# A change to a kernel

A Trainium2 kernel in raw Bass. Each change is traced through the code before it is run; then its result is given, and at the end why.

## The inputs

From the reference program:

~~~python
D_MODEL = 2048
BATCH = 1
SEQ = 256
DEPTH = 2
HEAD_DIM = 128
ATTN_WIDTH = D_MODEL // 2
N_HEADS_A = ATTN_WIDTH // HEAD_DIM
IDX_HEADS = 16
IDX_DIM = 64
INDEX_TOPK = 256
Q_BLOCK = 128
REL_BUCKETS = 32
REL_MAX_DIST = 128
CONV_CH = D_MODEL // 2
CONV_WIDTH = 31
POOL_WINDOWS = (2, 4, 8, 16)
POOL_GROUPS = len(POOL_WINDOWS)
POOL_CH = D_MODEL // POOL_GROUPS
N_GROUPS = 4
EXPERTS_PER_GROUP = 4
N_EXPERTS = N_GROUPS * EXPERTS_PER_GROUP
EXPERT_FF = D_MODEL // 4
INNER_TOPK = 2
IN_SPLITS = (ATTN_WIDTH, HEAD_DIM, HEAD_DIM, IDX_HEADS * IDX_DIM, IDX_DIM, IDX_HEADS, 2 * CONV_CH)
IN_WIDTH = sum(IN_SPLITS)
MIX_WIDTH = ATTN_WIDTH + CONV_CH
N_EVEN = (DEPTH + 1) // 2
N_ODD = DEPTH // 2
NORM_EPS = 1e-6
kernel_name = "dsa_conformer_pool_hmoe_hybrid"
_drawn_inputs = setup_inputs
def setup_inputs(seed: int = 0) -> dict:
    key = jax.random.key(seed)
    ks = jax.random.split(key, 24)
    def nrm(k, shape, scale):
        return jax.random.normal(k, shape, jnp.float32) * scale
    def gain(k, shape):
        return 1.0 + 0.05 * jax.random.normal(k, shape, jnp.float32)
    return {
        "x": nrm(ks[0], (BATCH, SEQ, D_MODEL), 1.0),
        "rel_bias": nrm(ks[1], (REL_BUCKETS, N_HEADS_A), 0.5),
        "mix_norm_e": gain(ks[2], (N_EVEN, D_MODEL)),
        "w_in_e": nrm(ks[3], (N_EVEN, D_MODEL, IN_WIDTH), D_MODEL ** -0.5),
        "q_norm_e": gain(ks[4], (N_EVEN, HEAD_DIM)),
        "k_norm_e": gain(ks[5], (N_EVEN, HEAD_DIM)),
        "conv_w_e": nrm(ks[6], (N_EVEN, CONV_WIDTH, CONV_CH), CONV_WIDTH ** -0.5),
        "conv_b_e": nrm(ks[7], (N_EVEN, CONV_CH), 0.02),
        "conv_ln_g_e": gain(ks[8], (N_EVEN, CONV_CH)),
        "conv_ln_b_e": nrm(ks[9], (N_EVEN, CONV_CH), 0.02),
        "w_out_e": nrm(ks[10], (N_EVEN, MIX_WIDTH, D_MODEL), MIX_WIDTH ** -0.5),
        "mix_norm_o": gain(ks[11], (N_ODD, D_MODEL)),
        "pool_w_o": nrm(ks[12], (N_ODD, POOL_GROUPS, POOL_CH, POOL_CH), POOL_CH ** -0.5),
        "pool_scale_o": gain(ks[13], (N_ODD, D_MODEL)),
        "ffn_norm": gain(ks[14], (DEPTH, D_MODEL)),
        "router_group_w": nrm(ks[15], (DEPTH, D_MODEL, N_GROUPS), D_MODEL ** -0.5),
        "router_group_b": nrm(ks[16], (DEPTH, N_GROUPS), 0.01),
        "router_expert_w": nrm(ks[17], (DEPTH, D_MODEL, N_EXPERTS), D_MODEL ** -0.5),
        "router_expert_b": nrm(ks[18], (DEPTH, N_EXPERTS), 0.01),
        "w_gate": nrm(ks[19], (DEPTH, N_EXPERTS, D_MODEL, EXPERT_FF), D_MODEL ** -0.5),
        "w_up": nrm(ks[20], (DEPTH, N_EXPERTS, D_MODEL, EXPERT_FF), D_MODEL ** -0.5),
        "w_down": nrm(ks[21], (DEPTH, N_EXPERTS, EXPERT_FF, D_MODEL), EXPERT_FF ** -0.5),
    }
def setup_inputs(seed=0):
    import zlib
    import numpy as np
    out = dict(_drawn_inputs(seed))
    spreads = {}
    factors = {'q_norm_e': 2.822,
     'k_norm_e': 2.755,
     'conv_ln_b_e': 3.107,
     'router_group_b': 3.613,
     'router_expert_b': 4.706}
    for name, (base, spread) in spreads.items():
        noise = np.random.default_rng([zlib.crc32(name.encode()), seed]).standard_normal(out[name].shape)
        drawn = base * np.exp(spread * noise) if base else spread * noise
        out[name] = __import__('jax').numpy.asarray(drawn.astype(out[name].dtype))
    for name, factor in factors.items():
        out[name] = (out[name] * factor).astype(out[name].dtype)
    return out
~~~

## The kernel

This version passes the check below. Parts that the changes do not touch are left out, as marked.

~~~python
from contextlib import ExitStack
import numpy as np
import concourse.bass as bass
from concourse import mybir
ALU = mybir.AluOpType
ACT = mybir.ActivationFunctionType
F32 = mybir.dt.float32
I32 = mybir.dt.int32
F32R = mybir.dt.float32r
X = mybir.AxisListType.X
P = 128
D = 2048
SEQ = 256
NT = SEQ // P
KC = D // P
# ... lines 16 to 20 left out
CC = CCH // P
PAD = TAPS - 1
WINDOWS = (2, 4, 8, 16)
NG, EPG = 4, 4
NE = NG * EPG
FF = 512
FC = FF // P
# ... lines 28 to 36 left out
KVW = 256
IKW = 80
RING = 8
BLK = 4 * 512
HALF = BLK // 2
# ... lines 42 to 51 stand in the diff
V_ROWS = 3 * CC + 2
CW_ROWS = TAPS * CC
CW_HALF = CW_ROWS // 2
# ... lines 55 to 66 left out
JOBS = mixer0_jobs()
JOB_AT = {name: i for i, (name, _) in enumerate(JOBS)}
BANKS = dict(JOBS)
# ... lines 70 to 75 left out
def owner_before(name, bank):
    before = [n for n, banks in JOBS[:JOB_AT[name]] if bank in banks]
# ... lines 78 to 83 left out
def build(nc, a):
    x_in, out = a["x"], a["out"]
    ctx = ExitStack()
    with ctx:
        def sb(name, shape, dt=F32):
            return ctx.enter_context(nc.sbuf_tensor(name, shape, dt))
        def sem(name):
            return ctx.enter_context(nc.semaphore(name))
        x_sb = sb("x_sb", [P, NT, D])
        xn = sb("xn", [P, NT * D])
        split_hi = sb("split_hi", [P, SPLITS, HALF], F32R)
# ... lines 95 to 101 stand in the diff
        router_b = sb("router_b", [P, 20])
        ones = sb("ones", [P, P])
        sumsq = sb("sumsq", [P, 4, NT])
        part_sq = sb("part_sq", [P, 4, NT, 4])
        meansq = sb("meansq", [P, 4, NT])
# ... lines 107 to 118 stand in the diff
        def cut(at, *shape):
            n = int(np.prod(shape))
            assert at + n <= WORK, (at, n)
            flat = work[:, at:at + n]
            if len(shape) == 2:
                flat = flat.rearrange("p (a b) -> p a b", b=shape[1])
            if len(shape) == 3:
                flat = flat.rearrange("p (a b c) -> p a b c", b=shape[1], c=shape[2])
            return flat, at + n
        STAGES = 3
        GAIN_AT = CC * (PAD + SEQ) + CC * SEQ
# ... lines 130 to 164 left out
        def cat_cut(at, a, b):
            return [cat[:, at + i * a * b:at + (i + 1) * a * b].rearrange("p (a b) -> p a b", b=b) for i in range(2)]
        hT = cat_cut(0, KC, SEQ)
        convT = cat_cut(0, CC, SEQ)
# ... lines 169 to 186 stand in the diff
        oneh, o3 = cut(o3, NT, NG)
        sel1, o3 = cut(o3, NT, NG)
        sel2, o3 = cut(o3, NT, NG)
        t4a, o3 = cut(o3, NT, NG)
        t4b, o3 = cut(o3, NT, NG)
        el, o3 = cut(o3, NT, EPG)
        ex_g, o3 = cut(o3, NT, NG)
        ex_e, o3 = cut(o3, NT, EPG)
        wgt, o3 = cut(o3, NT, EPG)
        prod, o3 = cut(o3, NT, NE)
        comb, o3 = cut(o3, NT, NPASS * EPG)
        rank_in, o3 = cut(o3, NT, NPASS)
# ... lines 199 to 210 stand in the diff
        CONV_TAPS = CC * TAPS
        router_in = sem("router_in")
# ... lines 213 to 282 left out
        moe = []
        for l in range(2):
            moe.append({n: sem(f"{n}_{l}") for n in (
# ... lines 286 to 292 stand in the diff
        def in_block(kq, col, n):
            return lambda slot: [(ring[:, slot, 0:4 * n].rearrange("p (k n) -> p k n", k=4),
                                  w_in[:, 4 * kq:4 * kq + 4, col:col + n])]
        def kvi_block(kq):
            def parts(slot):
                out = []
                for h in range(2):
                    rows = slice(4 * kq + 2 * h, 4 * kq + 2 * h + 2)
                    both = ring[:, slot, h * HALF:h * HALF + 2 * (KVW + IKW)].rearrange("p (k n) -> p k n", k=2)
# ... lines 302 to 309 left out
        for col in (GA0, GG0, K0, IQ0, IQ0 + 512, GA0 + 512, GG0 + 512, Q0, Q0 + 512):
            mixer_blocks += [kvi_block(kq) if col == K0 else in_block(kq, col, 512) for kq in range(4)]
        DIRECT0 = len(mixer_blocks)
        for half in (0, 2):
# ... lines 314 to 328 left out
        def raw_half(slot, half, n=HALF):
# ... lines 330 to 335 left out
        def unit_done(eng, l, p, e, kind):
            eng.wait_ge(moe[l]["used"], p * (2 * PASS_BLOCKS) + (8 * (UNITS.index((e, kind)) + 1) + SPLITS))
# ... lines 338 to 366 left out
        def _(sp):
# ... lines 368 to 393 left out
            def stream_round(l, base):
                split = moe[l]["lo"]
# ... lines 396 to 407 left out
            for l in range(2):
                for j in range(RING):
# ... lines 410 to 412 left out
                    elif owner < POOL0:
                        sp.wait_ge(moe[0]["lo"], splits_more + 2 * (owner - MOE0[0] + 1))
# ... lines 415 to 418 left out
                sp.wait_ge(moe[l]["route_done"], 1)
                more = sp.value_load(npass_i[0:1, 2 * l + 1:2 * l + 2], min_val=0, max_val=NG)
                with sp.If(more > 0):
                    for j in range(RING):
                        sp.wait_ge(moe[l]["lo"], 2 * (ROUND + j - RING + 1))
                        load_moe(l, 0, j)
                    stream_round(l, ROUND)
                if l == 0:
                    splits_more = more * (2 * PASS_BLOCKS)
                    for g in range(NG):
                        sp.wait_ge(moe[0]["lo"], splits_more + 2 * (ROUND - RING + g + 1))
# ... lines 430 to 432 left out
                else:
                    for i in range(8):
                        t, b = i // 4, i % 4
                        sp.wait_ge(moe[1]["x_moved"], more * 8 + (8 * (NG - 1) + i + 2))
                        cols = slice(b * 512, (b + 1) * 512)
                        sp.dma_start(out[0, t * P:(t + 1) * P, cols], x_sb[:, t, cols]).then_inc(x_stored, 16)
            sp.wait_ge(x_stored, 16 * 8)
        @block.gpsimd
        def _(pool):
# ... lines 442 to 448 left out
            def head_root(n, dst, tmp, src, width):
                nc.gpsimd.tensor_scalar(tmp, src, 1.0 / HD, EPS, ALU.mult, ALU.add).then_inc(head_ms, 1)
                pool.wait_ge(head_ms, n + 1)
                nc.gpsimd.tensor_tensor(dst, tmp, minus_half[:, 0:width], ALU.pow).then_inc(head_rs, 1)
# ... lines 453 to 456 left out
            for i in range(2):
                for t in range(NT):
                    pool.wait_ge(hsq_done, NT * i + t + 1)
                    heads = slice(4 * i, 4 * i + 4)
# ... lines 461 to 481 stand in the diff
                return nc.scalar.activation(out, in_, ACT.Copy, scale=scale)
            act.dma_start(const_sb[:], a["const"]).then_inc(ident_in, 16)
# ... lines 484 to 494 left out
            at = [0]
            def split_to(end):
                for u in range(at[0], end):
# ... lines 498 to 502 left out
                    copy(split_hi[:, u % SPLITS, 0:n], raw_half(b % RING, u % 2, n)).then_inc(mixer_hi, 1)
# ... lines 504 to 523 left out
            copy(cw_sb[:], ps[:, 2, 64:64 + CW_ROWS], 0.5).then_inc(vec_out, 1)
            act.wait_ge(vec_done, 2)
            copy(bias_row, ps[0:HEADS, 3, :]).then_inc(vec_out, 1)
# ... lines 527 to 600 left out
            for i in range(6):
                wait_job(f"pT{i}")
                dst = pT0[:, i * 512:(i + 1) * 512] if i < 2 else pT1[:, (i - 2) // 2, (i % 2) * 512:(i % 2) * 512 + 512]
                copy(dst, ps[:, BANKS[f"pT{i}"][0], :]).then_inc(pT_out, 1)
# ... lines 605 to 609 left out
            for h in range(2):
                act.wait_ge(ln_step, 2 + h)
                half = slice(4 * h, 4 * h + 4)
                nc.scalar.activation(vsq[:, half, :], conv[:, half, :], ACT.Square).then_inc(squared, 1)
            split_past("q1", 4)
            def hi_of_conv(j):
                act.wait_ge(conv_done, j + 1)
                copy(convT[0][:, 2 * j:2 * j + 2, :], conv[:, 2 * j:2 * j + 2, :]).then_inc(conv_hi, 1)
# ... lines 618 to 631 left out
            def moe_act(l):
# ... lines 633 to 644 left out
                def split(p, first, last):
                    for u in range(first, last):
                        if u % 2 == 0:
                            act.wait_ge(m["in"][moe_slot(l, u // 2)],
                                        p * (16 * PASS_BLOCKS // RING) + 16 * (u // 2 // RING + 1))
                        act.wait_ge(m["used"], p * (2 * PASS_BLOCKS) + (u + 1))
                        copy(split_hi[:, u % SPLITS, :], raw_half(moe_slot(l, u // 2), u % 2)).then_inc(m["hi"], 1)
                split(0, 0, 4)
                act.wait_ge(m["exp_in"], 1)
# ... lines 654 to 665 stand in the diff
                    act.dma_start(band, a["band"]).then_inc(band_in, 16)
                    load_router(act, 1)
                def y_hi():
# ... lines 669 to 677 stand in the diff
                            .then_inc(m["th_gate_done"], 1)
                    if not first_pass:
                        split(p, 0, 4)
# ... lines 681 to 694 stand in the diff
                    copy(pickT[:], ps[:, BANK_T, 0:NT * P].rearrange("p (t s) -> p t s", t=NT))
                    copy(comb_slot, ps[:, BANK_T, NT * P:NT * P + EPG]).then_inc(m["misc_out"], 1)
                    for e in range(1, EPG):
                        gate = 8 * UNITS.index((e, "g"))
                        split(p, 19 if e == 1 else gate - 4, gate + 10)
                        turned(e - 1)
                        split(p, gate + 10, gate + 12)
# ... lines 702 to 713 stand in the diff
                one_pass(0, True)
                with act.Fori(1, n) as p:
# ... lines 716 to 724 left out
            for u in range(2 * NG):
                if u == SPLITS:
                    for i in range(8):
                        act.wait_ge(dT_done, i + 1)
                        copy(dT[0][:, 2 * i:2 * i + 2, :], ps[:, i, :].rearrange("p (c s) -> p c s", c=2)).then_inc(pooled_hi, 1)
# ... lines 730 to 733 left out
                copy(split_hi[:, u % SPLITS, :], raw_half((POOL0 + u // 2) % RING, u % 2)).then_inc(pool_hi, 1)
            moe_act(1)
        @block.vector
        def _(dve):
            tt = nc.vector.tensor_tensor
            ts = nc.vector.tensor_scalar
            stt = nc.vector.scalar_tensor_tensor
            nc.vector.memset(minus_half[:], -0.5)
            nc.vector.memset(ones[:], 1.0).then_inc(set_up, 1)
# ... lines 743 to 746 left out
            def norm(i, permuted):
                dve.wait_ge(sq_done, 8 * (i + 1))
                nc.vector.tensor_reduce(sumsq[:, i, :], part_sq[:, i], X, ALU.add).then_inc(sum_done, 1)
# ... lines 750 to 754 left out
                for n in range(4):
                    t, h = (n // 2, n % 2) if permuted else (n % 2, n // 2)
# ... lines 757 to 763 stand in the diff
                        dst, src, by = dst[:, half], src[:, half], by[:, half]
                    stt(out=dst, in0=src, scalar=rstd[:, i, t:t + 1], in1=by, op0=ALU.mult, op1=ALU.mult).then_inc(xn_done, 1)
            def low(dst, full, hi):
                return tt(dst, full, hi.bitcast(F32), ALU.subtract)
            def split_channels():
                for q in range(8):
                    t, kq = q // 4, q % 4
                    at = (slice(None), slice(4 * kq, 4 * kq + 4), slice(t * P, (t + 1) * P))
                    dve.wait_ge(normed_hi, q + 1)
                    low(hT[1][at], ps[:, q, :].rearrange("p (k s) -> p k s", k=4), hT[0][at]).then_inc(xT_out, 1)
# ... lines 774 to 784 left out
            at = [0, 0]
            taps_open = [0]
            def convolve(more):
                end = min(at[1] + more, taps_open[0])
                for n in range(at[1], end):
# ... lines 790 to 794 left out
                    else:
                        dve.wait_ge(conv_step, n - 1)
                        stt(out=conv[:, c, :], in0=uT[:, c, w:w + SEQ], scalar=tap, in1=conv[:, c, :],
                            op0=ALU.mult, op1=ALU.add).then_inc(conv_step, 1)
# ... lines 799 to 895 left out
            for t, (flat, lg) in enumerate(((flat0, logits0), (flat1, bias_sb))):
                wait_job(f"lg{t}")
                first, end = BANKS[f"lg{t}"][0], BANKS[f"lg{t}"][-1] + 1
# ... lines 899 to 909 left out
            def add_x(n, t, bank):
                cols = x_sb[:, t, n * 512:(n + 1) * 512]
# ... lines 912 to 923 left out
            for h in range(2):
                half = conv[:, 4 * h:4 * h + 4, :]
# ... lines 926 to 933 left out
            def scale_conv(j):
                if j == 0:
                    wait_job("rstd")
                two = conv[:, 2 * j:2 * j + 2, :]
                tt(two, two, ps[:, BANKS["rstd"][0], 0:SEQ].unsqueeze(1).to_broadcast([P, 2, SEQ]), ALU.mult).then_inc(ln_step, 1)
            def silu(j):
                dve.wait_ge(th_conv_done, j + 1)
                two = conv[:, 2 * j:2 * j + 2, :]
                stt(out=two, in0=th_conv[:, 2 * j:2 * j + 2, :], scalar=1.0, in1=two, op0=ALU.add, op1=ALU.mult) \
                    .then_inc(conv_done, 1)
            def lo_of_conv(j):
                dve.wait_ge(conv_hi, j + 1)
                two = slice(2 * j, 2 * j + 2)
                low(convT[1][:, two, :], conv[:, two, :], convT[0][:, two, :]).then_inc(conv_lo, 1)
# ... lines 948 to 964 left out
            def moe_dve(l):
# ... lines 966 to 970 left out
                def split(p, first, last):
                    for u in range(first, last):
                        dve.wait_ge(m["hi"], p * (2 * PASS_BLOCKS) + (u + 1))
                        low(split_lo[:, u % SPLITS, :], raw_half(moe_slot(l, u // 2), u % 2), split_hi[:, u % SPLITS, :]) \
                            .then_inc(m["lo"], 1)
                split(0, 0, 4)
                steps = [0]
                def chain(ins):
                    steps[0] += 1
                    ins.then_inc(m["route_step"], 1)
                    dve.wait_ge(m["route_step"], steps[0])
# ... lines 982 to 987 left out
                col = lambda i: stat[:, i, :].unsqueeze(2)
# ... lines 989 to 994 left out
                chain(tt(oneh, glog, col(0).to_broadcast([P, NT, NG]), ALU.subtract))
                tick_off().then_inc(m["exp_in"], 1)
                dve.wait_ge(m["exp_out"], 1)
# ... lines 998 to 1017 stand in the diff
                chain(tt(el, el, col(3).to_broadcast([P, NT, EPG]), ALU.subtract))
                tick_off().then_inc(m["exp_in"], 1)
                chain(tt(sel1, sel1, sel2, ALU.add))
# ... lines 1021 to 1024 left out
                chain(tt(col(6), col(6), col(2), ALU.mult))
                chain(tt(wgt, wgt, col(6).to_broadcast([P, NT, EPG]), ALU.mult))
                chain(ts(wgt, wgt, 0.5, None, ALU.mult))
# ... lines 1028 to 1034 stand in the diff
                chain(nc.vector.tensor_copy(npass_i[:, 2 * l + 1:2 * l + 2], cnt[:, 1:2]))
                chain(ts(cnt[:, 2:3], cnt[:, 1:2], float(NG), None, ALU.add))
                chain(nc.vector.tensor_copy(npass_i[:, 2 * l:2 * l + 1], cnt[:, 2:3]))
                nc.vector.tensor_copy(comb_now, comb[:, :, 0:EPG])
                tick_off().then_inc(m["x_moved"], 1)
                tick_off().then_inc(m["route_done"], 1)
# ... lines 1041 to 1053 stand in the diff
                    low(y[1][:, cols], ps[:, BANK_Y + b, :], y[0][:, cols]).then_inc(m["y_lo"], 1)
                def add_y(p, i):
                    t, b = i // 4, i % 4
# ... lines 1057 to 1065 stand in the diff
                            op0=ALU.add, op1=ALU.mult).then_inc(m["gated_done"], 1)
                    def times_up(e):
                        dve.wait_ge(m["gated_done"], p * EPG + (e + 1))
                        dve.wait_ge(m["misc_out"], p + 1)
                        unit_done(dve, l, p, e, "u")
                        by_j = lambda t: t.rearrange("p (j k) -> p j k", k=FC)
                        stt(out=act.rearrange("p (k j) -> p j k", k=FC), in0=by_j(gated[:, e % 2, :]),
                            scalar=comb_slot[:, e:e + 1], in1=by_j(ps[:, 2, :]), op0=ALU.mult, op1=ALU.mult) \
# ... lines 1074 to 1089 stand in the diff
                        split(p, at + 4, at + 10)
                        turned_lo(e - 1)
                        split(p, at + 10, at + 12)
                        if e == 1:
                            dve.wait_ge(m["misc_done"], p + 1)
                            pick_tokens(p + 1)
                        split(p, at + 12, at + 13)
                        gate(e)
# ... lines 1098 to 1111 stand in the diff
                with dve.Fori(1, n) as p:
                    one_pass(p)
                for b in range(4):
                    y_lo(more + (NG - 1), b)
                dve.wait_ge(m["x_moved"], more * 8 + (8 * (NG - 1) + 1))
# ... lines 1117 to 1131 left out
            for i in range(8):
# ... lines 1133 to 1138 left out
                tt(mixed[:, i % 2, :], ps[:, i, :], scale_bc[:, g * 512:(g + 1) * 512], ALU.mult).then_inc(mix_step, 1)
                dve.wait_ge(mix_step, 2 * i + 1)
                cols = x_sb[:, t, g * 512:(g + 1) * 512]
                tt(cols, mixed[:, i % 2, :], cols, ALU.add).then_inc(mix_step, 1)
            moe_dve(1)
        @block.tensor
        def _(pe):
            mm = nc.tensor.matmul
            def turn(dst, src, n=P):
                return nc.tensor.transpose(dst, src, ident[0:n, 0:n])
            pe.wait_ge(ident_in, 16)
            pe.wait_ge(set_up, 1)
            def turn_vectors():
# ... lines 1152 to 1156 left out
                mm(ps[0:HEADS, 3, :], rel_sb, one_hot, start=True, stop=True).then_inc(vec_done, 1)
            def turn_x(i, n):
                for q in range(8):
                    t, kq = q // 4, q % 4
# ... lines 1161 to 1167 stand in the diff
                for b in BANKS[name]:
                    if (owner := owner_before(name, b)) is not None:
                        signal, count = emptied(owner)
                        pe.wait_ge(signal, count)
            def product(out, stationary, moving, start, stop, **how):
                (sh, sl), (mh, ml) = stationary, moving
                mm(out, sh, mh, start=start, stop=False, **how)
                mm(out, sh, ml, start=False, stop=False, **how)
                return mm(out, sl, mh, start=False, stop=stop, **how)
            def pick_parts(parts, *index):
                return [part[index] for part in parts]
            ALL = slice(None)
# ... lines 1180 to 1187 left out
            def channels_job(name, between=lambda q: None):
                start_job(name)
                for q in range(8):
                    between(q)
                    w = next_unit(2, 512)
                    for k in range(2):
                        first, end = q == 0 and k == 0, q == 7 and k == 1
# ... lines 1195 to 1373 left out
            def moe_pe(l):
                m = moe[l]
                pe.sem_inc(m["used"], SPLITS)
                turn_x(1 if l == 0 else 3, 1 + l)
                pe.wait_ge(router_in, 16 * 4 * (l + 1))
                for t in range(NT):
                    for k in range(KC):
                        last = mm(ps[:, 2, 32 * t:32 * t + 20], hT32[:, k, t * P:(t + 1) * P], router_w[:, k, :],
# ... lines 1382 to 1413 stand in the diff
                    last.then_inc(m["scattered"], 1)
                def one_pass(p, first_pass=False):
                    unit_no = [0]
                    def weights(k, n):
                        u = unit_no[0]
# ... lines 1419 to 1427 stand in the diff
                            last.then_inc(m["used"], 1)
                            between(q)
                    def turn_act(e):
                        pe.wait_ge(m["act_done"], p * EPG + (e + 1))
                        if e == 0:
                            pe.wait_ge(m["misc_out"], p + 1)
# ... lines 1434 to 1470 stand in the diff
                n = pe.value_load(npass_i[0:1, 2 * l:2 * l + 1], min_val=NG, max_val=2 * NG)
                one_pass(0, True)
# ... lines 1473 to 1479 stand in the diff
                if c % 8 == 0:
                    pe.wait_ge(xn_done, 4 * 2 + 2 * (c // 8) + 2)
                bank, off, g = c // 2, (c % 2) * SEQ, c // 4
# ... lines 1483 to 1498 left out
                    last.then_inc(mix_done, 1)
            moe_pe(1)
# ... lines 1501 to 1507 stand in the diff
    const = np.concatenate([np.eye(P, dtype=np.float32), before, slots, causal, prio, np.eye(P, dtype=np.float32)[::-1]], axis=1)
    dist = np.maximum(255 - np.arange(512), 0)
# ... lines 1510 to 1533 left out
~~~

## The check

Each version is built for the chip and then run in the instruction-level simulator with its race detector on. The run must end, and the outputs must be finite and agree with the reference within bounds. A version can fail by a data race, a semaphore race, a deadlock, NaN or inf, wrong values, a read of memory that it has not written, or a refusal by the build. The simulator fills memory that was never written with NaN and refuses most reads of bytes that still belong to an earlier tile.

## Change 1, to the kernel above

~~~diff
--- before.py
+++ after.py
@@ -42,10 +42,10 @@
 SPLITS = 4
 ROUND = NG * EPG * 12
 PASS_BLOCKS = EPG * 12
-UNITS = [(0, "g"), (0, "u"), (1, "g"), (0, "d"), (1, "u"), (2, "g"), (1, "d"), (2, "u"), (3, "g"), (2, "d"),
-         (3, "u"), (3, "d")]
+UNITS = [(0, "g"), (0, "u"), (1, "g"), (0, "d"), (1, "u"), (2, "g"), (1, "d"), (2, "u"), (3, "g"), (3, "u"),
+         (2, "d"), (3, "d")]
 BANK_U, BANK_T, BANK_Y = 2, 3, 4
-GATHER_BANK = (0, 1, 0, 1)
+GATHER_BANK = (0, 1, 4, 5, 6, 7, 0, 1)
 SCATTER_AT = (1, 3, 5, 7, 9, 11, 13, 14)
 NPASS = 2 * NG + 1
 V_CB, V_LG, V_LB, V_QN, V_KN = 0, CC, 2 * CC, 3 * CC, 3 * CC + 1
@@ -95,7 +95,7 @@
         split_lo = sb("split_lo", [P, SPLITS, HALF], F32R)
         cat = sb("cat", [P, 4 * D], F32R)
         ring = sb("ring", [P, RING, BLK])
-        const_sb = sb("const_sb", [P, 4 * P + SEQ + 8])
+        const_sb = sb("const_sb", [P, 5 * P + SEQ + 8])
         vec_sb = sb("vec_sb", [P, V_ROWS])
         cw_sb = sb("cw_sb", [P, CW_ROWS])
         router_w = sb("router_w", [P, KC, 20])
@@ -107,12 +107,13 @@
         rstd = sb("rstd", [P, 4, NT])
         minus_half = sb("minus_half", [P, 8])
         tick = sb("tick", [P, 24])
-        upside = const_sb[:, 3 * P + SEQ + 8:]
         ident = const_sb[:, 0:P]
         before = const_sb[:, P:2 * P]
-        slot_no = const_sb[:, 2 * P:3 * P]
-        causal = const_sb[:, 3 * P:3 * P + SEQ]
-        prio = const_sb[:, 3 * P + SEQ:3 * P + SEQ + 4]
+        slot_no = const_sb[:, 2 * P:4 * P]
+        causal = const_sb[:, 4 * P:4 * P + SEQ]
+        prio = const_sb[:, 4 * P + SEQ:4 * P + SEQ + 4]
+        upside = const_sb[:, 4 * P + SEQ + 8:]
+        sorted_x = xn[:].rearrange("p (k s) -> p k s", k=KC)
         pickT = sb("pickT", [P, NT, P], F32R)
         WORK = 9968
         work = sb("work", [P, WORK])
@@ -169,18 +170,17 @@
         attnT = xn[:, NT * HEADS * HD:].rearrange("p (h s) -> p h s", h=HEADS)
         dT = cat_cut(0, KC, SEQ)
         hgT = cat_cut(0, KC, P)
-        actT = cat_cut(2 * D, FC, P)
+        actT = [cat_cut(2 * D + i * 2 * FF, FC, P) for i in range(2)]
         y = [cat[:, (2 + i) * D:(3 + i) * D] for i in range(2)]
         scale_bc = gain
         next_gain, o2 = cut(0, D)
         mixed, o2 = cut(o2, 2, 512)
         band, _ = cut(GAIN_AT + D + STAGES * 512, NT, 4 * SEQ)
         hT32, _ = cut(0, KC, SEQ)
-        stage, end = cut(GAIN_AT + D, STAGES, 512)
         th_gate, o3 = cut(0, 2, 512)
         gated, o3 = cut(o3, 2, 512)
         act, o3 = cut(o3, 512)
-        pick, o3 = cut(o3, NT, P)
+        pick, o3 = cut(o3, NT, 2 * P)
         comb_now, o3 = cut(o3, NT, EPG)
         comb_slot, o3 = cut(o3, EPG)
         lgt, o3 = cut(o3, NT, 20)
@@ -199,12 +199,16 @@
         gmax, o3 = cut(o3, NT, 1)
         stat, o3 = cut(o3, 8, NT)
         cnt, o3 = cut(o3, NG)
+        lower, o3 = cut(o3, NT, NG)
+        late, o3 = cut(o3, NT, 1)
+        window, o3 = cut(o3, NPASS)
         assert o3 <= GAIN_AT
         vec_rows = conv.rearrange("p a b -> p (a b)")[:, 0:3 * P].rearrange("p (a b) -> p a b", a=3)
         one_hot = conv.rearrange("p a b -> p (a b)")[0:BUCKETS, 512:1024]
         rel_sb = conv.rearrange("p a b -> p (a b)")[0:BUCKETS, 1024:1024 + HEADS]
         bias_row = conv.rearrange("p a b -> p (a b)")[0:HEADS, 1536:2048]
         npass_i = sb("npass_i", [P, 4], I32)
+        window_i = sb("window_i", [P, 2 * NPASS], I32)
         ps = ctx.enter_context(nc.psum_tensor("ps", [P, 8, 512], F32))
         bias_dram = nc.dram_tensor("bias_dram", [HEADS, 512], F32, kind="Internal").ap()
         CHUNK_PAIRS = ((0, 1), (2, 3), (4, 5), (6, 7))
@@ -286,7 +290,7 @@
                 "router_done", "route_step", "exp_out", "exp_in", "rank_done", "route_done", "pick_ready", "gathered", "gather_out",
                 "rank_in", "misc_done", "misc_out", "th_gate_done", "gated_done", "act_done",
                 "actT_done", "actT_out", "slots_hi",
-                "actT_hi", "staged", "y_hi", "y_lo", "scattered", "x_moved", "hi", "lo", "used")})
+                "actT_hi", "sorted_out", "y_hi", "y_lo", "scattered", "x_moved", "hi", "lo", "used")})
             moe[l]["in"] = [sem(f"moe_in{l}_{s}") for s in range(RING)]
         w_in = a["w_in_e"][0].rearrange("(p k) n -> p k n", k=KC)
         w_out = a["w_out_e"][0].rearrange("(c p) n -> p c n", p=P)
@@ -461,21 +465,9 @@
                     head_root(1 + NT * i + t, hrs[:, t, heads], hms[:, t, heads], hsq[:, t, heads], 4)
             pool.wait_ge(ln_step, 4)
             nc.gpsimd.tensor_tensor(rstd_conv, rvar, minus_half[:, 0:NT], ALU.pow).then_inc(ln_pool, 1)
-            def add_passes(l):
-                m = moe[l]
-                pool.wait_ge(m["route_done"], 1)
-                n = pool.value_load(npass_i[0:1, 2 * l:2 * l + 1], min_val=NG, max_val=2 * NG)
-                with pool.Fori(1, n) as p:
-                    for i in range(8):
-                        t, b = i // 4, i % 4
-                        pool.wait_ge(m["staged"], (p - 1) * 8 + (i + 1))
-                        cols = x_sb[:, t, b * 512:(b + 1) * 512]
-                        nc.gpsimd.tensor_tensor(cols, stage[:, i % STAGES, :], cols, ALU.add).then_inc(m["x_moved"], 1)
             root(1)
-            add_passes(0)
             root(2)
             root(3)
-            add_passes(1)
         @block.scalar
         def _(act):
             def copy(out, in_, scale=1.0):
@@ -654,12 +646,16 @@
                 nc.scalar.activation(ex_g, oneh, ACT.Exp).then_inc(m["exp_out"], 1)
                 act.wait_ge(m["exp_in"], 2)
                 nc.scalar.activation(ex_e, el, ACT.Exp).then_inc(m["exp_out"], 1)
-                def slots_hi(p, q):
-                    act.wait_ge(m["gathered"], p * 4 + (q + 1))
-                    copy(hgT[0][:, 4 * q:4 * q + 4, :], ps[:, GATHER_BANK[q], :].rearrange("p (k s) -> p k s", k=4)) \
-                        .then_inc(m["slots_hi"], 1)
-                for q in range(4):
-                    slots_hi(0, q)
+                def slots_hi(p, q, w):
+                    if q == 0:
+                        unit_done(act, l, p - 1, EPG - 1, "u")
+                    copy(hgT[0][:, 4 * q:4 * q + 4, :], sorted_x[:, 4 * q:4 * q + 4, bass.ds(w, P)]).then_inc(m["slots_hi"], 1)
+                for i in range(8):
+                    act.wait_ge(m["gathered"], i + 1)
+                    two = slice(2 * i, 2 * i + 2)
+                    both = ps[:, GATHER_BANK[i], :].rearrange("p (k s) -> p k s", k=2)
+                    copy(sorted_x[:, two, :], both).then_inc(m["sorted_out"], 1)
+                    copy(hgT[0][:, two, :], both[:, :, 0:P]).then_inc(m["slots_hi"], 1)
                 act.wait_ge(m["route_done"], 1)
                 if l == 0:
                     load_gain(2, a["mix_norm_o"])
@@ -669,9 +665,10 @@
                     for b in range(4):
                         copy(y[0][:, b * 512:(b + 1) * 512], ps[:, BANK_Y + b, :]).then_inc(m["y_hi"], 1)
                 def one_pass(p, first_pass=False):
+                    w = act.value_load(window_i[0:1, bass.ds(p + (l * NPASS + 1), 1)], min_val=0, max_val=P)
                     def turned(e):
                         act.wait_ge(m["actT_done"], p * EPG + (e + 1))
-                        copy(actT[0], ps[:, BANK_T, :].rearrange("p (k s) -> p k s", k=FC)).then_inc(m["actT_hi"], 1)
+                        copy(actT[e % 2][0], ps[:, BANK_T, :].rearrange("p (k s) -> p k s", k=FC)).then_inc(m["actT_hi"], 1)
                     def tanh(e):
                         unit_done(act, l, p, e, "g")
                         nc.scalar.activation(th_gate[:, e % 2, :], ps[:, e % 2, :], ACT.Tanh, scale=0.5) \
@@ -681,14 +678,6 @@
                         y_hi()
                     for u in range(4, 19):
                         split(p, u, u + 1)
-                        if not first_pass and u - 3 in SCATTER_AT:
-                            i = SCATTER_AT.index(u - 3)
-                            act.wait_ge(m["scattered"], (p - 1) * 8 + (i + 1))
-                            if i == 0:
-                                act.wait_ge(m["x_moved"], (p - 1) * 8 + 1)
-                            if i >= STAGES:
-                                act.wait_ge(m["x_moved"], (p - 1) * 8 + (i - STAGES + 2))
-                            copy(stage[:, i % STAGES, :], ps[:, BANK_Y + i % 4, :]).then_inc(m["staged"], 1)
                         if u == 10:
                             tanh(0)
                     act.wait_ge(m["misc_done"], p + 1)
@@ -702,12 +691,16 @@
                         tanh(e)
                         if e < EPG - 1:
                             split(p, gate + 12, gate + 20)
-                    split(p, gate + 12, 92)
-                    for q in range(3):
-                        slots_hi(p + 1, q)
+                    split(p, gate + 12, 84)
+                    slots_hi(p + 1, 0, w)
+                    split(p, 84, 88)
                     turned(EPG - 1)
+                    split(p, 88, 90)
+                    slots_hi(p + 1, 1, w)
+                    split(p, 90, 92)
+                    slots_hi(p + 1, 2, w)
                     split(p, 92, 94)
-                    slots_hi(p + 1, 3)
+                    slots_hi(p + 1, 3, w)
                     split(p, 94, 96)
                 more = act.value_load(npass_i[0:1, 2 * l + 1:2 * l + 2], min_val=0, max_val=NG)
                 n = act.value_load(npass_i[0:1, 2 * l:2 * l + 1], min_val=NG, max_val=2 * NG)
@@ -757,7 +750,7 @@
                     dst, src, by = xn[:, t * D:(t + 1) * D], x_sb[:, t, :], next_gain if i == 3 else gain
                     if permuted:
                         half = slice(8 * h, 8 * h + 8)
-                        dst = dst.rearrange("p (k j) -> p k j", k=KC)[:, half, :]
+                        dst = sorted_x[:, half, t * P:(t + 1) * P]
                         src, by = [z.rearrange("p (j k) -> p k j", k=KC)[:, half, :] for z in (src, by)]
                     else:
                         half = slice(h * D // 2, (h + 1) * D // 2)
@@ -998,20 +991,29 @@
                 chain(nc.vector.tensor_reduce(col(1), ex_g, X, ALU.add))
                 chain(nc.vector.reciprocal(col(2), col(1)))
                 first_max(oneh, glog, col(0))
+                chain(tt(lower, prio.unsqueeze(1).to_broadcast([P, NT, NG]), gmax.to_broadcast([P, NT, NG]), ALU.is_lt))
                 tick_off().then_inc(m["rank_in"], 1)
                 p4 = prod.rearrange("p t (g e) -> p t g e", g=NG)
                 chain(tt(p4, lgt[:, :, NG:20].rearrange("p t (g e) -> p t g e", g=NG),
                          oneh.unsqueeze(3).to_broadcast([P, NT, NG, EPG]), ALU.mult))
                 chain(nc.vector.tensor_reduce(el, prod.rearrange("p t (g e) -> p t e g", g=NG), X, ALU.add))
                 dve.wait_ge(m["rank_done"], 1)
-                rank = ps[:, BANK_T, 0:16].rearrange("p (t c) -> p t c", t=NT)[:, :, 0:NG]
-                chain(stt(out=rank_in[:, :, 0:NG], in0=rank, scalar=1.0, in1=oneh, op0=ALU.add, op1=ALU.mult))
-                chain(ts(rank_in[:, :, NG:2 * NG], rank_in[:, :, 0:NG], -1.0 - P, None, ALU.add))
-                chain(ts(rank_in[:, :, 0:NG], rank_in[:, :, 0:NG], -1.0, None, ALU.add))
+                place = ps[:, BANK_T, 0:16].rearrange("p (t c) -> p t c", t=NT)[:, :, 0:NG]
+                chain(tt(t4b, place, oneh, ALU.mult))
+                chain(nc.vector.tensor_reduce(col(7), t4b, X, ALU.add))
+                for t in range(NT):
+                    last = ts(pick[:, t, :], slot_no, stat[:, 7, t:t + 1], None, ALU.is_equal)
+                last.then_inc(m["pick_ready"], 1)
+                rank = ps[:, BANK_T, 32:48].rearrange("p (t c) -> p t c", t=NT)[:, :, 0:NG]
+                chain(stt(out=t4a, in0=rank, scalar=float(P), in1=oneh, op0=ALU.is_ge, op1=ALU.mult))
+                chain(nc.vector.tensor_reduce(late, t4a, X, ALU.max))
+                nc.vector.memset(window[:, NG:], float(P))
+                chain(ts(window[:, 0:NG], ps[:, BANK_T, 24:24 + NG], float(P), None, ALU.min))
+                for t in range(NT):
+                    ts(rank_in[:, t, 0:NG], window[:, 0:NG], -1.0, stat[:, 7, t:t + 1], ALU.mult, ALU.add)
+                ts(rank_in[:, :, NG:2 * NG], col(7).to_broadcast([P, NT, NG]), -float(P), None, ALU.add)
                 nc.vector.memset(rank_in[:, :, 2 * NG:], -1.0)
-                for t in range(NT):
-                    last = ts(pick[:, t, :], slot_no, rank_in[:, t, 0:1], None, ALU.is_equal)
-                last.then_inc(m["pick_ready"], 1)
+                chain(nc.vector.tensor_copy(window_i[:, l * NPASS:(l + 1) * NPASS], window))
                 first_max(sel1, el, col(3))
                 chain(stt(out=t4b, in0=sel1, scalar=NEG, in1=el, op0=ALU.mult, op1=ALU.add))
                 first_max(sel2, t4b, col(4))
@@ -1028,7 +1030,8 @@
                 c4 = comb[:, :, 0:NE].rearrange("p t (g e) -> p t g e", g=NG)
                 chain(tt(c4, wgt.unsqueeze(2).to_broadcast([P, NT, NG, EPG]),
                          oneh.unsqueeze(3).to_broadcast([P, NT, NG, EPG]), ALU.mult))
-                nc.vector.tensor_copy(comb[:, :, NE:2 * NE], comb[:, :, 0:NE])
+                chain(tt(comb[:, :, NE:2 * NE], comb[:, :, 0:NE], late.to_broadcast([P, NT, NE]), ALU.mult))
+                chain(tt(comb[:, :, 0:NE], comb[:, :, 0:NE], comb[:, :, NE:2 * NE], ALU.subtract))
                 nc.vector.memset(comb[:, :, 2 * NE:], 0.0)
                 chain(nc.vector.tensor_reduce(cnt[:, 0:1], ps[:, BANK_T, 16:16 + NG], X, ALU.max))
                 chain(ts(cnt[:, 1:2], cnt[:, 0:1], float(P), float(NG), ALU.is_gt, ALU.mult))
@@ -1041,13 +1044,12 @@
                 def pick_tokens(p):
                     nc.vector.tensor_copy(comb_now, comb[:, :, bass.ds(p * EPG, EPG)])
                     for t in range(NT):
-                        last = ts(pick[:, t, :], slot_no, rank_in[:, t, bass.ds(p, 1)], None, ALU.is_equal)
+                        last = ts(pick[:, t, 0:P], slot_no[:, 0:P], rank_in[:, t, bass.ds(p, 1)], None, ALU.is_equal)
                     last.then_inc(m["pick_ready"], 1)
-                def slots_lo(p, q):
-                    dve.wait_ge(m["slots_hi"], p * 4 + (q + 1))
+                def slots_lo(p, q, w):
+                    dve.wait_ge(m["slots_hi"], p * 4 + (q + 5))
                     part = (slice(None), slice(4 * q, 4 * q + 4))
-                    low(hgT[1][part], ps[:, GATHER_BANK[q], :].rearrange("p (k s) -> p k s", k=4), hgT[0][part]) \
-                        .then_inc(m["gather_out"], 1)
+                    low(hgT[1][part], sorted_x[:, 4 * q:4 * q + 4, bass.ds(w, P)], hgT[0][part]).then_inc(m["gather_out"], 1)
                 def y_lo(p, b):
                     dve.wait_ge(m["y_hi"], p * 4 + (b + 1))
                     cols = slice(b * 512, (b + 1) * 512)
@@ -1057,9 +1059,12 @@
                     dve.wait_ge(m["scattered"], p * 8 + (i + 1))
                     cols = x_sb[:, t, b * 512:(b + 1) * 512]
                     tt(cols, ps[:, BANK_Y + b, :], cols, ALU.add).then_inc(m["x_moved"], 1)
-                for q in range(4):
-                    slots_lo(0, q)
+                for i in range(8):
+                    dve.wait_ge(m["slots_hi"], i + 1)
+                    two = slice(2 * i, 2 * i + 2)
+                    low(hgT[1][:, two, :], sorted_x[:, two, 0:P], hgT[0][:, two, :]).then_inc(m["gather_out"], 1)
                 def one_pass(p, first_pass=False):
+                    w = dve.value_load(window_i[0:1, bass.ds(p + (l * NPASS + 1), 1)], min_val=0, max_val=P)
                     def gate(e):
                         dve.wait_ge(m["th_gate_done"], p * EPG + (e + 1))
                         stt(out=gated[:, e % 2, :], in0=th_gate[:, e % 2, :], scalar=1.0, in1=ps[:, e % 2, :],
@@ -1074,16 +1079,22 @@
                             .then_inc(m["act_done"], 1)
                     def turned_lo(e):
                         dve.wait_ge(m["actT_hi"], p * EPG + (e + 1))
-                        low(actT[1], ps[:, BANK_T, :].rearrange("p (k s) -> p k s", k=FC), actT[0]).then_inc(m["actT_out"], 1)
+                        low(actT[e % 2][1], ps[:, BANK_T, :].rearrange("p (k s) -> p k s", k=FC), actT[e % 2][0]) \
+                            .then_inc(m["actT_out"], 1)
                     if not first_pass:
                         split(p, 0, 4)
                     for i in range(12):
                         if not first_pass and i < 4:
                             y_lo(p - 1, i)
                         split(p, 4 + i, 5 + i)
+                        if not first_pass and i in SCATTER_AT:
+                            add_y(p - 1, SCATTER_AT.index(i))
                         if i == 8:
                             gate(0)
-                    split(p, 16, 20)
+                    for u in range(16, 20):
+                        split(p, u, u + 1)
+                        if not first_pass and u - 4 in SCATTER_AT:
+                            add_y(p - 1, SCATTER_AT.index(u - 4))
                     times_up(0)
                     for e in range(1, EPG):
                         at = 8 * UNITS.index((e, "g"))
@@ -1098,14 +1109,19 @@
                         if e < EPG - 1:
                             split(p, at + 13, at + 28)
                             times_up(e)
-                    split(p, at + 13, 92)
+                    split(p, at + 13, 84)
                     times_up(EPG - 1)
-                    for q in range(3):
-                        slots_lo(p + 1, q)
+                    split(p, 84, 86)
+                    slots_lo(p + 1, 0, w)
+                    split(p, 86, 89)
                     turned_lo(EPG - 1)
-                    split(p, 92, 94)
-                    slots_lo(p + 1, 3)
-                    split(p, 94, 96)
+                    split(p, 89, 91)
+                    slots_lo(p + 1, 1, w)
+                    split(p, 91, 93)
+                    slots_lo(p + 1, 2, w)
+                    split(p, 93, 95)
+                    slots_lo(p + 1, 3, w)
+                    split(p, 95, 96)
                 more = dve.value_load(npass_i[0:1, 2 * l + 1:2 * l + 2], min_val=0, max_val=NG)
                 n = dve.value_load(npass_i[0:1, 2 * l:2 * l + 1], min_val=NG, max_val=2 * NG)
                 one_pass(0, True)
@@ -1161,7 +1177,7 @@
                     if kq % 2 == 0:
                         pe.wait_ge(xn_done, 4 * i + 2 * t + kq // 2 + 1)
                     for k in range(4 * kq, 4 * kq + 4):
-                        last = turn(ps[:, q, (k % 4) * P:(k % 4 + 1) * P], xn[:, t * D + k * P:t * D + (k + 1) * P])
+                        last = turn(ps[:, q, (k % 4) * P:(k % 4 + 1) * P], sorted_x[:, k, t * P:(t + 1) * P])
                     last.then_inc(xT_done, 1)
                 pe.wait_ge(xT_out, 8 * (n + 1))
             def start_job(name):
@@ -1382,32 +1398,35 @@
                                   start=(k == 0), stop=(k == KC - 1))
                 last.then_inc(m["router_done"], 1)
                 pe.wait_ge(m["rank_in"], 1)
-                mm(ps[:, BANK_T, 0:NG], before, oneh[:, 0, :], start=True, stop=True)
-                mm(ps[:, BANK_T, 8:8 + NG], ones[:], oneh[:, 0, :], start=True, stop=False)
-                mm(ps[:, BANK_T, 8:8 + NG], before, oneh[:, 1, :], start=False, stop=True)
-                mm(ps[:, BANK_T, 16:16 + NG], ones[:], oneh[:, 0, :], start=True, stop=False)
-                mm(ps[:, BANK_T, 16:16 + NG], ones[:], oneh[:, 1, :], start=False, stop=True).then_inc(m["rank_done"], 1)
-                def gather(p, quads=range(4)):
-                    pe.wait_ge(m["pick_ready"], p + 1)
-                    for q in quads:
-                        if q >= 2:
-                            pe.wait_ge(m["gather_out"], p * 4 + (q - 1))
-                        for k in range(4 * q, 4 * q + 4):
-                            for t in range(NT):
-                                last = mm(ps[:, GATHER_BANK[q], (k % 4) * P:(k % 4 + 1) * P],
-                                          xn[:, t * D + k * P:t * D + (k + 1) * P], pick[:, t, :],
-                                          start=(t == 0), stop=(t == NT - 1))
-                        last.then_inc(m["gathered"], 1)
-                gather(0)
+                for t in range(NT):
+                    cols = slice(8 * t, 8 * t + NG)
+                    mm(ps[:, BANK_T, cols], before, oneh[:, t, :], start=True, stop=False)
+                    if t:
+                        mm(ps[:, BANK_T, cols], ones[:], oneh[:, 0, :], start=False, stop=False)
+                    mm(ps[:, BANK_T, cols], ones[:], lower[:, 0, :], start=False, stop=False)
+                    mm(ps[:, BANK_T, cols], ones[:], lower[:, 1, :], start=False, stop=True)
+                for at, what in ((16, oneh), (24, lower)):
+                    mm(ps[:, BANK_T, at:at + NG], ones[:], what[:, 0, :], start=True, stop=False)
+                    mm(ps[:, BANK_T, at:at + NG], ones[:], what[:, 1, :], start=False, stop=True)
+                mm(ps[:, BANK_T, 32:32 + NG], before, oneh[:, 0, :], start=True, stop=True)
+                mm(ps[:, BANK_T, 40:40 + NG], before, oneh[:, 1, :], start=True, stop=False)
+                mm(ps[:, BANK_T, 40:40 + NG], ones[:], oneh[:, 0, :], start=False, stop=True).then_inc(m["rank_done"], 1)
+                pe.wait_ge(m["pick_ready"], 1)
+                for i in range(8):
+                    if i >= 6:
+                        pe.wait_ge(m["slots_hi"], i - 5)
+                    for k in (2 * i, 2 * i + 1):
+                        for t in range(NT):
+                            last = mm(ps[:, GATHER_BANK[i], (k % 2) * SEQ:(k % 2 + 1) * SEQ],
+                                      sorted_x[:, k, t * P:(t + 1) * P], pick[:, t, :], start=t == 0, stop=t == NT - 1)
+                    last.then_inc(m["gathered"], 1)
                 pe.wait_ge(m["route_done"], 1)
-                def scatter(p, i, last_pass=False):
+                def scatter(p, i):
                     t, b = i // 4, i % 4
                     if t == 0:
                         pe.wait_ge(m["y_lo"], p * 4 + (b + 1))
-                    elif last_pass:
+                    else:
                         pe.wait_ge(m["x_moved"], p * 8 + (b + 2))
-                    else:
-                        pe.wait_ge(m["staged"], p * 8 + (b + 1))
                     for part in range(2):
                         last = mm(ps[:, BANK_Y + b, :], pickT[:, t, :], y[part][:, b * 512:(b + 1) * 512],
                                   start=part == 0, stop=part == 1)
@@ -1419,9 +1438,11 @@
                         unit_no[0] += 1
                         pe.wait_ge(m["lo"], p * (2 * PASS_BLOCKS) + (u + 1))
                         return unit(u % SPLITS, k, n)
-                    def project(bank, between=lambda q: None):
+                    def project(bank, between=lambda q: None, fresh=False):
                         for q in range(8):
                             w = weights(2, 512)
+                            if fresh and (first_pass or q % 2 == 0):
+                                pe.wait_ge(m["gather_out"], q + 1 if first_pass else p * 4 + (q // 2 + 5))
                             for k in range(2):
                                 last = product(ps[:, bank, :], pick_parts(hgT, ALL, 2 * q + k), pick_parts(w, ALL, k),
                                                q == 0 and k == 0, q == 7 and k == 1)
@@ -1434,37 +1455,36 @@
                         for k in range(FC):
                             last = turn(ps[:, BANK_T, k * P:(k + 1) * P], act[:, k * P:(k + 1) * P])
                         last.then_inc(m["actT_done"], 1)
-                    def down(e):
+                    def down(e, between=lambda n: None):
                         pe.wait_ge(m["actT_out"], p * EPG + (e + 1))
                         if e == 0 and not first_pass:
-                            pe.wait_ge(m["staged"], p * 8)
+                            pe.wait_ge(m["x_moved"], p * 8 + 1)
                         for k in range(FC):
                             for half in range(2):
+                                between(2 * k + half)
                                 w = weights(2, 512)
                                 for n in range(2):
-                                    last = product(ps[:, BANK_Y + 2 * half + n, :], pick_parts(actT, ALL, k),
+                                    last = product(ps[:, BANK_Y + 2 * half + n, :], pick_parts(actT[e % 2], ALL, k),
                                                    pick_parts(w, ALL, n), e == 0 and k == 0, e == EPG - 1 and k == FC - 1)
                                 last.then_inc(m["used"], 1)
-                    pe.wait_ge(m["gather_out"], p * 4 + 4)
                     def beside_first(u):
                         if not first_pass and u in SCATTER_AT:
                             scatter(p - 1, SCATTER_AT.index(u))
                         if u == 15:
+                            pe.wait_ge(m["pick_ready"], p + 1)
                             for t in range(NT):
-                                turn(ps[:, BANK_T, t * P:(t + 1) * P], pick[:, t, :])
+                                turn(ps[:, BANK_T, t * P:(t + 1) * P], pick[:, t, 0:P])
                             for t in range(NT):
-                                last = mm(ps[:, BANK_T, SEQ:SEQ + EPG], pick[:, t, :], comb_now[:, t, :],
+                                last = mm(ps[:, BANK_T, SEQ:SEQ + EPG], pick[:, t, 0:P], comb_now[:, t, :],
                                           start=(t == 0), stop=(t == NT - 1))
                             last.then_inc(m["misc_done"], 1)
                     for e, kind in UNITS:
                         if kind == "g":
-                            project(e % 2, (lambda q: turn_act(e - 1) if q == 5 else None) if e else beside_first)
+                            project(e % 2, (lambda q: turn_act(e - 1) if q == 5 else None) if e else beside_first, e == 0)
                         elif kind == "u":
                             project(BANK_U, (lambda q: None) if e else (lambda q: beside_first(8 + q)))
-                            if e == EPG - 1:
-                                gather(p + 1, range(3))
-                                turn_act(e)
-                                gather(p + 1, range(3, 4))
+                        elif e == EPG - 2:
+                            down(e, lambda n: turn_act(EPG - 1) if n == 4 else None)
                         else:
                             down(e)
                 more = pe.value_load(npass_i[0:1, 2 * l + 1:2 * l + 2], min_val=0, max_val=NG)
@@ -1473,7 +1493,7 @@
                 with pe.Fori(1, n) as p:
                     one_pass(p)
                 for i in range(8):
-                    scatter(more + (NG - 1), i, True)
+                    scatter(more + (NG - 1), i)
             moe_pe(0)
             pe.wait_ge(band_in, 16)
             for c in range(KC):
@@ -1501,7 +1521,7 @@
 def shape_constants():
     i = np.arange(P)
     before = (i[:, None] < i[None, :]).astype(np.float32)
-    slots = np.broadcast_to(i.astype(np.float32), (P, P))
+    slots = np.broadcast_to(np.arange(2 * P, dtype=np.float32), (P, 2 * P))
     s = np.arange(SEQ)
     causal = np.where(s[None, :] - P <= i[:, None], 0.0, NEG).astype(np.float32)
     prio = np.broadcast_to(np.array([4, 3, 2, 1, 0, 0, 0, 0], np.float32), (P, 8))
~~~

### Trace

1. The hunks, in order.
 - `UNITS`: (3,"u") becomes index 9 and (2,"d") index 10. `GATHER_BANK` becomes (0,1,4,5,6,7,0,1).
 - `const_sb` grows by P columns. `slot_no` has 256 columns and `upside` moves. `sorted_x` is a [P,16,256] view of `xn`.
 - `actT` becomes two buffers in `cat`; `stage` goes; `pick` is 256 wide. `lower`, `late`, `window`, `window_i` are new; semaphore `staged` becomes `sorted_out`.
 - GpSimd loses `add_passes`; DVE does `add_y` in every pass.
 - ACT copies 8 gather banks once, later slicing `sorted_x` at a window; its tail order changes.
 - DVE: `norm` writes `sorted_x`; routing computes sorted places; `slots_lo` reads `sorted_x`; the split schedule changes.
 - PE: `turn_x`, rank matmuls, one gather of 8 groups, `scatter`, `project(..., fresh)`, `down(..., between)`.
 - Host `slots` is 256 wide.

2. Constants. The host columns are 128+128+256+256+8+128 = 904, and `const_sb` has 5*128+256+8 = 904. `upside` starts at 4P+SEQ+8 = 776, the last eye. Layout agrees.

3. Space in bytes per partition: `x_sb`, `xn`, `split_hi`, `split_lo` 65536; `cat` 32768; `ring` 65536; `const_sb` 3616; `vec_sb` 104; `cw_sb` 992; `router_w` 1280; `router_b` 80; `ones` 512; the six small ones 352; `pickT` 1024; `work` 39872; `npass_i` 16; `window_i` 72. The total is 211760 against about 208 KiB (the Trainium skill's SBUF page), leaving about 1,200. Lines 130 to 164 are left out and could hold further tensors, so this stays a small doubt. Inside `work`, `pick` ends at 1024+1024+512+512 = 3072, and the small tiles that follow end well under `GAIN_AT` = 4336.

4. Are the places right? `lower` is `prio < gmax`, so it is 1 for groups after the chosen one; its column sum is the start of group g. `place` for t=1 adds `before`@oneh1, `ones`@oneh0 and both lowers. Each PSUM group is finished before the next `start=True` in BANK_T, so cleared bits harm none. Window g is min(start,128). With start 150 the window covers 128..255. A token with rank ≥128 has place ≥128 and is served by the extra window 128; `late` moves its weight to columns NE:2NE. Pass 7 prefetches window index 8 < 9, and for l=1 index 17 < 18. The values hold, provided the left-out `first_max` leaves the chosen priority in `gmax`.

5. DVE neighbours. `memset(window[:, NG:])` has no wait of its own, but the chained `ts(window[:,0:NG])` follows it, before the `window_i` copy. The `rank_in` writes are followed by the chained copy before `pick_tokens`. The in-place `comb` subtraction is chained. These close.

6. `sorted_x` aliasing. `norm(1)` at t=0, h=1 now writes columns above 2048, where `attnT` lies. `norm` waits `sq_done` 8*(i+1), which covers every x tile, and those need the out-projection first. In the gather, ACT writes `sorted_x[:, 2i:2i+2]` after `gathered` i+1, while PE reads only later k. Both close.

7. `actT[1]` lies at 5120..6144, inside `y[0]` (4096..6144). Is y still being scattered when it is written? `turned(1)` follows turn_act(1) in (2,"g"), after scatters at units 1..14. On the other side, down(3) reads `actT[1]`, and y banks are complete only after it. The wait in front of `y_hi` is in left-out lines 667-668. `turn_act(3)` rewrites BANK_T inside down(2), which has already waited `actT_out` p*4+3. Closed apart from that unseen wait.

8. Tail deadlock? ACT splits up to 84 need 80 units consumed. `slots_hi(p+1,0)` calls unit_done for (3,"u"): 8*10+4 = 84, also 80 consumed. PE does units 80..83, then turn_act(3) needs `times_up(3)`, which DVE runs after split 83. ACT splits 84..87 need up to 84 consumed, then `turned(3)`. Unit 88 needs `actT_out`, given after DVE split 88; that needs ACT split 88, with 85 consumed, and unit 84 has lo 85. Splits 92 and 95 need 89 and 92 consumed, and DVE has supplied lo 89 and 92. No cycle.

9. `x_moved` starts each layer at 1. Scatter i=4+b waits p*8+b+2, which is add_y(b) done. down(0) of pass p waits p*8+1, all eight of the previous pass. DVE's add_y(0) comes at i=1 and PE's scatter(0) before unit 1, after `y_lo`. Both counts match and only DVE increments.

10. `hgT` in later passes: slots_lo(1,0) waits 9 on `slots_hi`, and project at p=1, q=0 waits 4+0+5 = 9 on `gather_out`, q=6 waits 12. First pass: q=0..7 wait 1..8, two k each. Operand data is covered.

11. Is the output bank covered in the first pass as well? The removed `pe.wait_ge(m["gather_out"], p * 4 + 4)` stood before any project. Gather i=6 writes bank 0 (`GATHER_BANK[6]`), after `slots_hi` ≥1; i=7 writes bank 1 after `slots_hi` ≥2. ACT reads bank 0 for i=6 in `copy(sorted_x[:, two, :], both)` and `copy(hgT[0][:, two, :], ...)`, signalled by `slots_hi` 7. Next PE waits `route_done` 1, loads registers and runs project(0, ..., fresh) for (0,"g"). At q=0 it waits `lo` ≥1, given by the early split(0,0,4), and `gather_out` ≥1, which needs only `slots_hi` 1. Then `product(ps[:, 0, :], ...)` with start=True overwrites bank 0.

12. Does another path order the i=6 read before that write? `route_done` comes from DVE's tick before its `slots_lo` loop. Its ACT inputs are `exp_out` 1 and 2, both issued before ACT's gather copies. `slots_hi` waits on PE reach 2 at most. `lo` 1..4 come from before routing. `gather_out` 7 is first awaited at q=6, when bank 0 has been written for six q. So ACT's two bank-0 reads and PE's writes have no edge between them. The Trainium skill's PSUM page makes a TensorE write and a ScalarE read of one bank and quadrant at once a collision, unarbitrated, with wrong data for the reader.

13. Bank 1 is next written in (1,"g"), after `gather_out` 8 was awaited at q=7. Banks 4 to 7 are next written in down(0), also after it. Bank 0 alone is exposed, once in each layer.

14. Weighing. Ordering fails for bank 0 between gather group 6 and the first gate projection. Gather 7 usually gives ACT time, so values may come out right, but no semaphore enforces it, and a detector that works from ordering should report it. Routing arithmetic, windows, `actT` and the tail schedule hold. The space margin and the windowed register loads are lesser doubts. The forecast is a data race on PSUM bank 0.

Verdict before the run: it fails with a data race (chance of passing: 27 in 100).

### Result

The version failed with a data race.

~~~text
PsumBankConflict: PSUM bank conflict (core 0): Activation READ(ps) and the earlier PE WRITE(ps) both use PSUM bank 0, partitions 0-31, and nothing orders them: the earlier instruction is PE instruction #1981 and engine Activation is only synchronized with PE instructions through #1966.
Prior Instruction I-9525 :  PE Matmult out=[dt.float32@ps_set:[[4096, 128], [1, 512]]] in=[dt.float32r@split_lo_set+1536:[[4096, 128], [1, 512]], dt.float32r@cat_set+384:[[8192, 128], [1, 128]]] start_tensor_calc=False stop_tensor_calc=False tile_size=(128, 128) tile_position=(0, 0) 
Current Instruction I-2367 : ACT Activation wait:S[gathered_0]>=7 out=[dt.float32@xn_set+3072:[[4096, 128], [1, 512]]] in=[dt.float32@ps_set:[[4096, 128], [1, 512]], 0, 1, 0] func=ActivationFunctionType.Copy  update:S[sorted_out_0]++1
~~~

## Trying a fix

Steps 11 and 12 found this fault. The ACT read waiting `gathered_0` >= 7 is gather group 6 (xn offset 3072 is k = 12), and PE #1981 is a bank 0 projection, ordered only through #1966. PE must wait for the seventh `slots_hi` before projecting.

~~~diff
--- before.py
+++ after.py
@@ -1422,4 +1422,5 @@
                     last.then_inc(m["gathered"], 1)
                 pe.wait_ge(m["route_done"], 1)
+                pe.wait_ge(m["slots_hi"], 7)
                 def scatter(p, i):
                     t, b = i // 4, i % 4
~~~

The seventh `slots_hi` comes from the second ACT copy of group 6, so both bank 0 reads precede the projection in each layer. ACT needs only `gathered` 7 for it, already issued by PE, so no cycle arises; the eighth increment follows the counted seven on one engine. Bank 1 stays covered by `gather_out` 8. The remaining risk is a later fault hidden behind this one, such as the windowed reads or the sorted routing, which trace cleanly. Chance of passing: 81 in 100.

The patched version passed the check.

The run confirms that the added wait cures the reported conflict; the patched version was not run on a chip. The try's "ordered only through #1966" misplaces a number: that is how far ACT is synchronized with PE. "PE must wait" is too strong: moving gather groups 6 and 7 to other banks, with matching waits, is another place to mend. The wait gives up the first projection's overlap with ACT's copies up to group 6.

## Why change 1 failed

The deciding rule is from the Trainium skill's PSUM page: accesses by TensorE and ScalarE to one bank and quadrant must be ordered. Before the change, `pe.wait_ge(m["gather_out"], p * 4 + 4)` stood in front of every projection, so the last gathered group had been read first.

The PSUM page says a chip does not arbitrate: it raises `PSUM_COLLISION`, and reads can return wrong data. Whether the accesses overlap there was not run.

The trace in hindsight. Steps 11 and 12 decided the case, and the message names the pair they describe.

Step 12 is false in part. "ACT's two bank-0 reads and PE's writes have no edge between them" holds only for q = 0 to 3. At q = 4 PE waits `lo` 5, which DVE gives in `one_pass`, after its loop has awaited `slots_hi` 8. Four q are exposed.

Step 1 is false where it says "8 gather banks": `GATHER_BANK` spreads eight groups over six banks, and banks 0 and 1 each hold two of them in turn. Step 9 is false where it puts PE's scatter(0) before unit 1: in `project`, `between(q)` stands after `last.then_inc(m["used"], 1)`, so the scatter follows unit 1. Its counts stand.

Step 4 rested on left-out `first_max`. Step 7 is false where it puts the wait in front of `y_hi` in "left-out lines 667-668": those lines are printed, as `load_router(act, 1)` and `def y_hi():`, and hold no wait. Inside a pass the order comes from `split(p, 0, 4)`, which stands right before `y_hi()`: its last unit waits `used` p * 96 + 4, so PE has consumed all 96 units of each earlier pass. Only what stands around the last `y_hi`, after the loop, is left out. Step 14's "usually gives ACT time" was a guess. The patched version keeps the routing, tail schedule and tensor sizes and passes, so those doubts, the margin of about 1,200 bytes included, are settled for the check.

To carry over. When one wait for a whole batch is replaced by per-piece waits, check the output bank as well as the operands: the first write into a reused PSUM bank must be ordered after the last read, in the same quadrants, of the last piece held there.
